# A change to a kernel

A Trainium2 kernel in raw Bass. Each change is traced through the code before it is run; then its result is given, and at the end why.

## The inputs

From the reference program:

~~~python
D_MODEL = 1024
BATCH = 1
SEQ = 128
DEPTH = 1
DEC_BATCH = 1
DEC_SEQ = 1024
PAST_LEN = 128
GRID_W = 64
ML_HEADS = 4
ML_DK = 128
ML_DV = 128
ML_WIDTH = ML_HEADS * ML_DV
HG_HEADS = 4
HG_DK = 128
HG_DV = 128
HG_WIDTH = HG_HEADS * HG_DV
AT_HEADS = 8
AT_KV_HEADS = 2
AT_GROUP = AT_HEADS // AT_KV_HEADS
AT_HD = 64
AT_WIDTH = AT_HEADS * AT_HD
N_BRANCH = 3
BRANCH_W = ML_WIDTH
FFN_HIDDEN = -(-8 * D_MODEL // (3 * 256)) * 256
CHUNK = 64
Q_BLOCK = 128
ROPE_THETA = 10000.0
EPS = 1e-6
IN_SIZES = (ML_HEADS * ML_DK, ML_HEADS * ML_DK, ML_WIDTH, ML_WIDTH, 2 * 2 * ML_HEADS,
            HG_HEADS * HG_DK, 2 * HG_HEADS * HG_DK, HG_WIDTH, HG_WIDTH,
            AT_HEADS * AT_HD, AT_KV_HEADS * AT_HD, AT_KV_HEADS * AT_HD, N_BRANCH * D_MODEL)
IN_COLS = 2 * ML_HEADS * ML_DK + 2 * ML_WIDTH + 4 * ML_HEADS + 3 * HG_HEADS * HG_DK + 2 * HG_WIDTH + (AT_HEADS + 2 * AT_KV_HEADS) * AT_HD + N_BRANCH * D_MODEL
~~~

The reference program's inputs, by name, type and shape:

~~~text
x_prompt: float32 [1, 128, 1024]
x_sample: float32 [1, 1024, 1024]
c: float32 [1, 1024]
cache_k: float32 [1, 1, 128, 2, 64]
cache_v: float32 [1, 1, 128, 2, 64]
state_ml_C: float32 [1, 1, 2, 4, 128, 128]
state_ml_n: float32 [1, 1, 2, 4, 128]
state_ml_m: float32 [1, 1, 2, 4]
state_hg_S: float32 [1, 1, 2, 4, 128, 128]
c_ctx: float32 [1024]
w_ada: float32 [1, 1024, 6144]
b_ada: float32 [1, 6144]
norm1_g: float32 [1, 1024]
norm2_g: float32 [1, 1024]
w_in: float32 [1, 1024, 8464]
ml_gate_b: float32 [1, 2, 2, 4]
ml_norm_g: float32 [1, 512]
hg_lb_logits: float32 [1, 2, 512]
hg_norm_g: float32 [1, 512]
q_norm_g: float32 [1, 64]
k_norm_g: float32 [1, 64]
w_branch: float32 [1, 3, 512, 1024]
w_out: float32 [1, 1024, 1024]
w_ffn_in: float32 [1, 1024, 5632]
w_ffn_out: float32 [1, 2816, 1024]
final_g: float32 [1024]
~~~

## The kernel

This version passes the check below. Parts that the changes do not touch are left out, as marked.

~~~python
from contextlib import ExitStack
import concourse.bass as bass
import numpy as np
from concourse import mybir
F32 = mybir.dt.float32
F32R = mybir.dt.float32r
I32 = mybir.dt.int32
BF16 = mybir.dt.bfloat16
ALU = mybir.AluOpType
ACT = mybir.ActivationFunctionType
AX = mybir.AxisListType
P = 128
D = 1024
KD = D // P
CTX, LAT = 128, 1024
T = CTX + LAT
NT = T // P
TH = T // 3
HEADS = 4
DK = 128
AH, KV, HD = 8, 2, 64
# ... lines 22 to 28 left out
UNIT = KD * HALF
NTB = 5
TLAST = 2 * P + 16
TW = NTB * 512 + TLAST
NFQ, NBG = 10, 12
GR = 32 + 4
# ... lines 35 to 37 left out
def three_passes(pe, out, lhs, rhs, first, last):
    for n, (a, b) in enumerate(HL):
        mm = pe.matmul(out, lhs[a], rhs[b], start=first and n == 0, stop=last and n == 2)
    return mm
# ... lines 42 to 52 left out
    def sb(self, name, shape, dt=F32):
        return self.stack.enter_context(self.nc.sbuf_tensor(f"{self.tag}_{name}", shape, dt))
    def sem(self, name):
        handle = self.nc.alloc_semaphore(f"{self.tag}_{name}")
        self.sems.append(handle)
        return handle
# ... lines 59 to 62 left out
        self.eng, self.sem, self.n = eng, sem, 0
# ... lines 64 to 79 left out
        mm = pe.matmul(g.ps[r, bank, :], g.sc[:, k, :], w[:, k, :], start=k < 4, stop=k >= KD - 4)
# ... lines 81 to 83 left out
        mm = pe.matmul(cols[:, 8 * b + 2 * t:8 * b + 2 * t + 2], row[:, t * P:t * P + P], g.sel[:], start=True, stop=True)
# ... lines 85 to 93 left out
def front(nc, g):
    io, ps = g.io, g.ps
    WL = 2 * P
    WK = WL + 16
    NR = 2
    GROUPS = ((0, 1), (1, 4), (5, 4))
    with Phase(nc, "prj") as ph:
# ... lines 101 to 107 left out
        raw = [ph.sb(f"raw{i}", [P, UNIT]) for i in range(NR)]
# ... lines 109 to 140 left out
        TB = NTB + 1
        NB = TB + NFQ
# ... lines 143 to 175 left out
            def put(n, x):
                for d in range(2):
                    sp.dma_start(g.gate_dram[:, 2 * n + d, :], x[32 * d:32 * d + HEADS, :]).then_inc(gout, 16)
# ... lines 179 to 450 left out
        def _(v):
# ... lines 452 to 483 left out
            def gates():
# ... lines 485 to 508 left out
                u, a, ws, wk, nm = gf, gi, keep, cum, m
                tiles = lambda x: x[:].rearrange("h (n p) -> h n p", p=P)
                wide = lambda x: x[:].unsqueeze(2).broadcast_to([GR, NT, P])
# ... lines 512 to 566 left out
class Gates:
    def __init__(self, g, ph, first, count, banks):
        self.g, self.first, self.count, self.banks = g, first, count, banks
        self.raw = [ph.sb(f"graw{i}", [P, KD, P]) for i in range(2)]
# ... lines 571 to 574 left out
        self.hi, self.lo, self.mm, self.ev = (ph.sem(n) for n in ("ghi", "glo", "gmm", "gev"))
# ... lines 576 to 607 left out
    def put(self, act, u):
        r = (self.first + u // 3) * P
        act.wait_ge(self.ev, u + 1)
        act.dma_start(self.g.bg_dram[r:r + P, u % 3 * TH:u % 3 * TH + TH], self.stage[u % 3][:]).then_inc(self.out[u % 3], 16)
    def store(self, act, n):
        for u in self._next("ACT", n, 3 * self.count):
            j, t = u // 3, u % 3
            act.wait_ge(self.mm, u + 1)
            if j:
                act.wait_ge(self.out[t], 16 * j)
            act.activation(self.stage[t][:], self.g.ps[:, self.banks[u % len(self.banks)], 0:TH], ACT.Copy).then_inc(self.ev, 1)
            if u:
                self.put(act, u - 1)
            if t == 2 and j + 2 < self.count:
                self.high(act, j + 2)
# ... lines 623 to 630 left out
def mlstm(nc, g):
    io, ps = g.io, g.ps
# ... lines 633 to 635 left out
    with Phase(nc, "mls") as ph:
# ... lines 637 to 656 left out
        sem = {n: ph.sem(n) for n in ("const", "r6", "wsl", "mol", "mask", "misc", "cols", "dx", "wsx", "qw", "smm", "pw",
                                      "kt", "kw", "cmm", "st", "omm", "dve", "y", "sq", "ss", "ms", "rstd", "yn", "ytm",
                                      "yte", "yout", "cout")}
# ... lines 660 to 663 left out
        def _(sp):
            gate = lambda h, lo, hi: g.gate_dram[h, lo:hi, :].rearrange("r t -> (r t)")
# ... lines 666 to 849 left out
                    act.wait_ge(sem["yout"], 16 * h)
# ... lines 851 to 853 left out
                act.dma_start(g.y_dram[h * P:h * P + P, :], yt[:]).then_inc(sem["yout"], 16)
# ... lines 855 to 861 left out
            act.wait_ge(sem["yout"], 16 * HEADS)
# ... lines 863 to 944 left out
def hgrn(nc, g):
    io, ps = g.io, g.ps
    LEVELS = 8
    OUT = (4, 5, 6)
    with Phase(nc, "hgr") as ph:
# ... lines 950 to 965 left out
        sem = {n: ph.sem(n) for n in ("const", "mask", "hfl", "gates", "ini", "lmm", "pc", "upd", "far", "diag", "ktm", "kte",
                                      "smm", "dve", "omm", "sq", "ss", "ms", "rstd", "yn", "ytm", "yte", "yout", "cout", "st")}
        gates = Gates(g, ph, 12, 12, (7,))
        block = ph.block()
        def taken(l, d):
# ... lines 971 to 978 left out
                    sp.wait_ge(sem["yout"], 16 * (h - 1))
# ... lines 980 to 1185 left out
                act.dma_start(g.y_dram[(HEADS + h) * P:(HEADS + h) * P + P, :], yt[:]).then_inc(sem["yout"], 16)
# ... lines 1187 to 1194 left out
            act.wait_ge(sem["yout"], 16 * HEADS)
        @block.vector
        def _(v):
# ... lines 1198 to 1206 left out
            def work(h):
# ... lines 1208 to 1212 left out
                def widen(l, d):
# ... lines 1214 to 1220 left out
                    wide = lambda b: t2[:, :, b:b + 1].broadcast_to([P, T // (2 * size), size])
# ... lines 1222 to 1289 left out
def attention(nc, g):
    io, ps = g.io, g.ps
# ... lines 1292 to 1294 left out
    G = AH // KV
    QS = HD ** -0.5
    with Phase(nc, "att") as ph:
# ... lines 1298 to 1316 left out
        qt = [ph.sb(f"qt{i}", [P, G * P], F32R) for i in range(KV)]
        qm = [ph.sb(f"qm{i}", [P, G * P], F32R) for i in range(KV)]
        prc, ptc = ph.sb("prc", [P, AH * P]), ph.sb("ptc", [P, AH * P])
        pt = [ph.sb(f"pt{i}", [P, G * P]) for i in range(3)]
        mx = ph.sb("mx", [P, 2])
        rs = ph.sb("rs", [P, KV, G])
# ... lines 1323 to 1330 stand in the diff
        SHIFTS = range(0, 3)
        use = lambda i, k: 2 + 5 * i + k
        @block.sync
        def _(sp):
            tok = lambda c, w: g.tok_dram[:, c:c + w].rearrange("(t p) v -> p t v", p=P)
            with nc.allow_non_contiguous_dma(reason="rows of 64 values"):
                sp.dma_start(kn[:].rearrange("p t h d -> p t (h d)"), tok(C_AK, KV * HD)).then_inc(sem["load"], 16)
# ... lines 1338 to 1353 stand in the diff
            sp.dma_start(g.outs["k"], kn[:, 0].rearrange("p h d -> p (h d)")).then_inc(sem["kout"], 16)
            sp.dma_start(g.outs["v"], g.tok_dram[0:CTX, C_AV:C_AV + KV * HD]).then_inc(sem["kout"], 16)
            with sp.Fori(0, 7) as i:
# ... lines 1357 to 1362 stand in the diff
            gp.memset(khalf[:], -0.5).then_inc(sem["const"], 1)
# ... lines 1364 to 1387 left out
        def turn_queries(pe, kv, bank):
            for a in range(G):
                mm = pe.transpose(ps[:, bank, a * P:a * P + P], qpart[kv][:, a, 1:H2].bitcast(F32), g.ident[:])
            return mm
        def turn_shifts(pe, kv, bank):
            for a in range(G):
                mm = pe.transpose(ps[0:H1, bank, a * P:a * P + P], qpart[kv][:, a, 0:H1].bitcast(F32), g.ident[:])
# ... lines 1395 to 1400 stand in the diff
                rows = (P, H1)[part]
                for kv in range(KV):
                    for t0, nt in ((0, 4), (4, 4), (8, 2)):
                        if n >= 6:
                            pe.wait_ge(sem["kte"], n - 5)
                        for t in range(nt):
                            mm = pe.transpose(ps[0:rows, n % 6, t * P:t * P + P],
# ... lines 1408 to 1429 stand in the diff
            for c in range(AH):
# ... lines 1431 to 1436 stand in the diff
            def shift_scores(n, kv, a):
                if not (isinstance(n, int) and n + a == 0):
                    pe.wait_ge(sem["mx"], 4 * n + a)
                for c in SHIFTS:
                    mm = pe.matmul(ps[:, c, 0:TH], qt[kv][:, a * P:a * P + P], kt[0][:, kv, c * TH:c * TH + TH],
                                   start=True, stop=True)
                mm.then_inc(sem["s1"], 1)
            def shifts(n, kv, u):
                pe.wait_ge(sem["nm"], 4 * n + 4)
                pe.wait_ge(sem["pte"], u)
                turn_shifts(pe, kv, PT).then_inc(sem["ptm"], 1)
            def scores(n, kv, j):
                pe.wait_ge(sem["ex"], 9 * n + j + 1)
                out, at = ps[:, ST + j % 3, :], slice(j * P, j * P + P)
                pe.matmul(out, kt[0][:, kv, at], qt[kv][:], start=True, stop=False)
                pe.matmul(out, kt[1][0:H1, kv, at], qm[kv][0:H1, :], start=False, stop=True).then_inc(sem["s2"], 1)
            def values(n, kv, j):
                pe.wait_ge(sem["ex"], 9 * n + j + 4)
                if j == 0:
                    pe.wait_ge(sem["on"], n + 1)
# ... lines 1457 to 1460 left out
                mm.then_inc(sem["pv"], 1)
            def output(u, i):
                pe.wait_ge(sem["on"], 2 * i + 1)
                pe.wait_ge(sem["pte"], u)
# ... lines 1465 to 1467 left out
                mm.then_inc(sem["ptm"], 1)
# ... lines 1469 to 1471 left out
                pe.wait_ge(sem["pte"], use(i, 0 if kv == 0 else 3))
                if more:
                    if kv == 0:
                        pe.wait_ge(sem["part"], 2 * i + 2)
                    else:
                        pe.wait_ge(sem["part"], 2 * i + 3)
# ... lines 1478 to 1483 left out
                            pe.wait_ge(sem["pte"], u + 1)
# ... lines 1485 to 1493 left out
            pe.sem_inc(sem["pv"], 3)
# ... lines 1495 to 1504 stand in the diff
            group(7, 0, True)
            group(7, 1, False)
# ... lines 1507 to 1533 stand in the diff
                act.wait_ge(sem["ptm"], u + 1)
                act.activation(qt[kv][:], ps[:, PT, :], ACT.Copy).then_inc(sem["pte"], 1)
            def shifts(u, kv):
                act.wait_ge(sem["ptm"], u + 1)
                act.activation(qm[kv][0:H1, :], ps[0:H1, PT, :], ACT.Copy).then_inc(sem["pte"], 1)
            def output(u, i):
                act.wait_ge(sem["ptm"], u + 1)
                act.wait_ge(sem["yout"], 16 * i + 16)
                act.activation(yt[:].rearrange("p t n -> p (t n)"), ps[:, PT, :], ACT.Copy).then_inc(sem["pte"], 1)
                act.wait_ge(sem["pte"], u + 1)
                act.dma_start(g.y_dram[2 * 4 * P:, bass.ds(i * P, P)].rearrange("(t p) n -> p t n", p=P), yt[:]).then_inc(sem["yout"], 16)
            def group(i, kv, more):
# ... lines 1546 to 1548 left out
                for j in range(NT):
                    act.wait_ge(sem["s2"], 9 * n + j + 1)
                    act.wait_ge(sem["pv"], 9 * n + j + 1)
# ... lines 1552 to 1561 stand in the diff
            group(7, 0, True)
# ... lines 1563 to 1568 stand in the diff
            wide = lambda x, n: x.unsqueeze(2).broadcast_to([P, n, HD])
# ... lines 1570 to 1576 left out
            gq = grow[:, 0, :].rearrange("p (d e) -> p d e", e=2)
# ... lines 1578 to 1583 stand in the diff
            v.sem_inc(sem["kpow"], 2)
# ... lines 1585 to 1607 left out
            def norm_b(n, table):
# ... lines 1609 to 1611 left out
                v.tensor_tensor(qn[:], q[:], wide(qrs[:], AH), ALU.mult).then_inc(sem["qd"], 1)
            def split(kv, done):
# ... lines 1614 to 1619 stand in the diff
            for kv in range(KV):
# ... lines 1621 to 1631 left out
            split(0, sem["part"])
            split(1, sem["part"])
# ... lines 1634 to 1643 left out
            v.sem_inc(sem["on"], 1)
            def shift(n, kv, a):
                v.wait_ge(sem["s1"], 4 * n + a + 1)
                v.tensor_reduce(mx[:, a % 2:a % 2 + 1], ps[:, 0:3, 0:TH], AX.XY, ALU.max).then_inc(sem["mx"], 1)
                v.wait_ge(sem["mx"], 4 * n + a + 1)
                v.tensor_scalar(qpart[kv][:, a, 0:1], mx[:, a % 2:a % 2 + 1], -1.0, None, ALU.mult).then_inc(sem["nm"], 1)
            def normed(n, kv):
                v.wait_ge(sem["pv"], 9 * n + 12)
                link(v.reciprocal(rs[:, kv], heads(OB)[:, :, HD]))
                v.tensor_tensor(yk[:, kv], heads(OB)[:, :, 0:HD], rs[:, kv].unsqueeze(2).broadcast_to([P, G, HD]),
                                ALU.mult).then_inc(sem["on"], 1)
            def ahead(kv):
                if kv == 0:
                    return
                v.wait_ge(sem["mlhi"], 6)
                for k in range(4):
                    v.tensor_tensor(g.ys0[:, 4 + k, :], g.ys0[:, 4 + k, :].bitcast(F32), g.ys0[:, k, :].bitcast(F32), ALU.subtract)
                for b in range(2):
                    v.tensor_tensor(g.wt[:, 2 + b, :], g.wraw[:, 2048 * b:2048 * b + 2048], g.wt[:, b, :].bitcast(F32), ALU.subtract)
# ... lines 1663 to 1667 left out
                            v.wait_ge(sem["ptm"], use(i, 0))
                        else:
                            v.wait_ge(sem["ptm"], use(i, 3))
                        split(kv, sem["part"])
# ... lines 1672 to 1689 left out
def blend(nc, g):
# ... lines 1691 to 1706 stand in the diff
        junk = free[:, 8 * D:9 * D]
        ss, ms, rstd = (ph.sb(n, [P, NT]) for n in ("ss", "ms", "rstd"))
# ... lines 1709 to 1714 stand in the diff
        x_out = [ph.sem(f"x_out{i}") for i in range(2)]
        y_hi, y_lo, w_hi, w_lo, wo_hi, wo_lo = (ph.sem(n) for n in ("y_hi", "y_lo", "w_hi", "w_lo", "wo_hi", "wo_lo"))
        mm_done, taken, bg_sig, summed, m_hi, m_lo = (ph.sem(n) for n in ("mm_done", "taken", "bg_sig", "summed", "m_hi", "m_lo"))
# ... lines 1718 to 1720 left out
        ahead, next_hi = ph.sem("ahead"), ph.sem("next_hi")
# ... lines 1722 to 1761 stand in the diff
                gp.wait_ge(pool, i + 2)
                gp.tensor_tensor(rstd[:, i:i + 1], ms[:, i:i + 1], half[:], ALU.pow).then_inc(rstd_done, 1)
# ... lines 1764 to 1788 stand in the diff
                        if t in (4, 7):
# ... lines 1790 to 1802 left out
            def square(i):
# ... lines 1804 to 1811 left out
                act.activation(xs[i % 2], x1[i % 2], ACT.Copy, scale=rstd[:, i:i + 1]).then_inc(xs_done, 1)
            def split(i):
                act.wait_ge(h_full, i + 1)
                act.activation(h[0][:, :, i * P:i * P + P], hm[i % 2][:], ACT.Copy).then_inc(h_hi, 1)
            for i in range(NT):
# ... lines 1817 to 1823 stand in the diff
            act.wait_ge(x_out[0], 16 * 5)
            act.wait_ge(x_out[1], 16 * 4)
        @block.vector
# ... lines 1827 to 1837 stand in the diff
                v.tensor_tensor(wo[k][1], quarter[k % 4], wo[k][0].bitcast(F32), ALU.subtract).then_inc(wo_lo, 1)
            def merged_lo(k):
                v.wait_ge(m_hi, k + 1)
# ... lines 1841 to 1856 stand in the diff
                        link(v.tensor_tensor(into, into, part[t % 2], ALU.add))
                    if n == 2:
                        v.tensor_tensor(into, into, part[t % 2], ALU.add).then_inc(summed, 1)
# ... lines 1860 to 1911 left out
            v.tensor_tensor(g.wt[:, 2, :], raw[0], g.wt[:, 0, :].bitcast(F32), ALU.subtract)
            modulated(NT - 1)
# ... lines 1914 to 1932 stand in the diff
                if i >= 2:
                    pe.wait_ge(scaled, i - 1)
                for k in range(KD):
                    mm = pe.transpose(ps[:, 4 + 2 * (i % 2) + k // 4, k % 4 * P:k % 4 * P + P], xs[i % 2][:, k * P:k * P + P],
                                      g.ident[:])
                mm.then_inc(turned, 1)
            pe.wait_ge(taken, 8 * NB)
# ... lines 1940 to 1953 left out
def ffn(nc, g):
    io, ps = g.io, g.ps
# ... lines 1956 to 1965 stand in the diff
        xp, junk = g.wtf[:, 0, D:2 * D], g.wtf[:, 2, D:2 * D]
# ... lines 1967 to 1969 left out
        w_in, o_in = ph.sem("w_in"), ph.sem("o_in")
        w_hi, w_lo, p_hi, p_lo, o_gated, o_hi, o_lo = (ph.sem(n) for n in ("w_hi", "w_lo", "p_hi", "p_lo", "o_gated", "o_hi", "o_lo"))
        gu_mm, silu, prod, a_hi, a_lo = (ph.sem(n) for n in ("gu_mm", "silu", "prod", "a_hi", "a_lo"))
        out_mm, added, cleared, x1_in, g2_in, last_in = (ph.sem(n) for n in ("out_mm", "added", "cleared", "x1_in", "g2_in", "last_in"))
        prompt, squared, rstd_done, y_done, y_out = (ph.sem(n) for n in ("prompt", "squared", "rstd_done", "y_done", "y_out"))
        GATE, UP, OUT = 0, 3, 6
        L, LS = NH - 1, 1
# ... lines 1977 to 1979 left out
        def _(sp):
            def load(j):
                sp.wait_ge(w_lo, j)
                sp.dma_start(raw, io["w_ffn_in"][bass.ds(j, 1)].rearrange("a p n -> (a p) n")).then_inc(w_in, 16)
            def load_out(j):
# ... lines 1985 to 1992 stand in the diff
            with sp.Fori(0, NH - 2) as i:
# ... lines 1994 to 1996 left out
            sp.dma_start(oraw, io["w_ffn_out"][L * P:L * P + P, :]).then_inc(o_in, 16)
            sp.wait_ge(w_lo, NH)
            sp.dma_start(g2p, g.gate_rows[0, D:2 * D].partition_broadcast(P)).then_inc(last_in, 16)
            sp.dma_start(fg, io["final_g"].partition_broadcast(P)).then_inc(last_in, 16)
            sp.wait_ge(gu_mm, 6 * L)
            sp.dma_start(xp, g.x1_dram[0:P, :]).then_inc(last_in, 16)
            for i in range(NT):
                sp.wait_ge(y_done, i + 1)
                dst = g.outs["y_sample"][i * P - P:i * P, :] if i else g.outs["y_prompt"]
# ... lines 2006 to 2080 left out
        def _(v):
            v.sem_inc(prod, 3)
            v.sem_inc(added, 2)
            def w_split(j, s, first=False):
                v.wait_ge(w_hi, j + 1)
                v.tensor_tensor(w[1][s].rearrange("p k n -> p (k n)"), raw1 if first else raw,
                                w[0][s].rearrange("p k n -> p (k n)").bitcast(F32), ALU.subtract).then_inc(w_lo, 1)
            def add(n, u, bank):
                dst = g.acc[:, u // 2, u % 2 * 512:u % 2 * 512 + 512]
                v.wait_ge(out_mm, n + u + 1)
                v.tensor_tensor(dst, dst, ps[:, bank, :], ALU.add).then_inc(added, 1)
# ... lines 2092 to 2094 left out
            def prompt_lo(j, s, hi, lo):
# ... lines 2096 to 2102 stand in the diff
            def times_up(j, t, n):
                r = slice(t * TH, t * TH + TH)
                v.wait_ge(gu_mm, 6 * j + n + 1)
                v.wait_ge(silu, 3 * j + t + 4)
                v.tensor_tensor(gate[:, r], gate[:, r], ps[:, UP + t, 0:TH], ALU.mult).then_inc(prod, 1)
            def a_split(j, s, t):
                r = slice(t * TH, t * TH + TH)
                v.wait_ge(a_hi, 3 * j + t + 1)
                v.tensor_tensor(a[1][s][:, r], gate[:, r], a[0][s][:, r].bitcast(F32), ALU.subtract).then_inc(a_lo, 1)
            def step(j, s, first=False):
# ... lines 2113 to 2121 left out
                for t in range(3):
# ... lines 2123 to 2126 left out
                    if not first:
# ... lines 2128 to 2134 stand in the diff
            with v.Fori(0, NH // 2 - 1) as i:
# ... lines 2136 to 2185 left out
        def _(pe):
            def out(j, s, us):
                for u in us:
# ... lines 2189 to 2196 left out
                    ws = [pw[0], pw[1]] if u < 2 else [x[s] for x in ow]
# ... lines 2198 to 2218 left out
            def last_out(u):
# ... lines 2220 to 2232 left out
                for j in (L - 1, L):
                    s = j % 2
                    ws = [x[s] for x in ow] if u >= 2 else pw if j < L else pw_last
# ... lines 2236 to 2252 left out
def build(nc, io, outs):
    with ExitStack() as stack:
        g = Core()
        g.io, g.outs = io, outs
        dram = lambda name, shape: nc.dram_tensor(name, shape, F32).ap()
        g.gate_rows = dram("gate_rows", [2, 2 * D])
        g.tok_dram = dram("tok_dram", [T, TW])
        g.feat_dram = dram("feat_dram", [NFQ * HALF, T])
        g.bg_dram = dram("bg_dram", [NBG * HALF, T])
        g.gate_dram = dram("gate_dram", [HEADS, 10, T])
# ... lines 2263 to 2268 stand in the diff
        g.mod = sb("mod", [P, 4, KD, 2])
# ... lines 2270 to 2282 left out
        with nc.sbuf_tensor("yf", [P, NT, D], F32) as g.yf:
            pass
        g.ys0 = sb("ys0", [P, KD, T], F32R)
        with nc.sbuf_tensor("wtf", [P, 4, UNIT], F32) as g.wtf:
            pass
        g.wt = sb("wt", [P, 4, UNIT], F32R)
        with nc.sbuf_tensor("wraw", [P, 2 * UNIT], F32) as g.wraw:
# ... lines 2290 to 2292 left out
        g.merged = sb("merged", [P, KD, T])
        with nc.sbuf_tensor("xf", [P, KD, T], F32) as g.xf:
            pass
        g.xb = sb("xb", [P, KD, T], F32R)
        with nc.sbuf_tensor("zf", [P, 6 * D + 5 * T], F32) as g.zf:
# ... lines 2298 to 2304 stand in the diff
    k, n = a.shape
    return np.ascontiguousarray(a.reshape(k // P, P, n // width, width).transpose(2, 1, 0, 3)
                                .reshape(n // width, P, k // P * width))
def lay_out(i):
    w_in = np.asarray(i["w_in"])[0]
# ... lines 2310 to 2318 left out
    wt = tok.reshape(2, 4, P, NTB, 512).transpose(3, 0, 2, 1, 4).reshape(2 * NTB, P, UNIT)
# ... lines 2320 to 2371 left out
def kernel(**inputs):
# ... lines 2373 to 2376 left out
    io = {name[3:]: nc.dram_tensor(name, a.shape, mybir.dt.from_np(a.dtype), kind="ExternalInput").ap()
          for name, a in arrays.items()}
    outs = {name: nc.dram_tensor(f"out_{name}", shape, F32, kind="ExternalOutput").ap() for name, shape in OUTS}
# ... lines 2380 to 2382 left out
    kv = (1, 1, CTX, KV, HD)
# ... lines 2384 to 2387 left out
~~~

## The check

Each version is built for the chip and then run in the instruction-level simulator with its race detector on. The run must end, and the outputs must be finite and agree with the reference within bounds. A version can fail by a data race, a semaphore race, a deadlock, NaN or inf, wrong values, a read of memory that it has not written, or a refusal by the build. The simulator fills memory that was never written with NaN and refuses most reads of bytes that still belong to an earlier tile.

## Change 1, to the kernel above

~~~diff
--- before.py
+++ after.py
@@ -1323,8 +1323,9 @@
         mxc, rsc = ph.sb("mxc", [P, AH]), ph.sb("rsc", [P, AH])
         y = ph.sb("y", [P, AH, HD])
         yt = ph.sb("yt", [P, 4, P])
+        b0st = [ph.sb(f"b0st{i}", [P, TH]) for i in range(3)]
         names = ("load qload const knd kpow kout ktm kte qd qpow rope cpart qtm qte csmm cmx cex cptm cpte comm cdone "
-                 "part s1 mx nm ptm pte s2 ex pv on yout kv dve mly mlw mlhi")
+                 "part s1 mx nm ptm pte s2 ex pv on yout kv dve mly mlw mlhi b0y b0w b0yh b0wh b0yl b0wl b0mm b0ev b0out")
         sem = {n: ph.sem(n) for n in names.split()}
         block = ph.block()
         PT, ST, OB = 3, 4, 7
@@ -1338,16 +1339,19 @@
                 sp.dma_start(kr[:, 8].rearrange("p h d -> p (h d)"), io["cache_k"]).then_inc(sem["load"], 16)
                 sp.dma_start(grow[:].rearrange("p a d -> p (a d)"), io["qk_g"].partition_broadcast(P)).then_inc(sem["load"], 16)
                 sp.dma_start(tab[:], io["rope"]).then_inc(sem["load"], 16)
+                for b in range(2):
+                    if b == 0:
+                        sp.dma_start(g.wraw[:, 0:2048], io["w_branch"][0]).then_inc(sem["b0w"], 16)
+                    else:
+                        for k in range(4):
+                            sp.dma_start(g.ys0[:, 4 + k, :].bitcast(F32), g.y_dram[k * P:k * P + P, :]).then_inc(sem["b0y"], 16)
+                        sp.dma_start(g.wraw[:, 2048:4096], io["w_branch"][1]).then_inc(sem["b0w"], 16)
                 sp.dma_start(q[:].rearrange("p h d -> p (h d)"), g.tok_dram[0:P, C_AQ:C_AQ + AH * HD]).then_inc(sem["qload"], 16)
                 for kv in range(KV):
                     src = g.tok_dram[:, C_AV + kv * HD:C_AV + kv * HD + HD]
                     sp.dma_start(va[:, 0:8, kv, 0:HD], src[CTX:T, :].rearrange("(t p) v -> p t v", p=P)).then_inc(sem["kv"], 16)
                     sp.dma_start(va[:, 9, kv, 0:HD], src[0:CTX, :]).then_inc(sem["kv"], 16)
                     sp.dma_start(va[:, 8, kv, 0:HD], io["cache_v"][:, kv * HD:kv * HD + HD]).then_inc(sem["kv"], 16)
-            for k in range(4):
-                sp.dma_start(g.ys0[:, 4 + k, :].bitcast(F32), g.y_dram[k * P:k * P + P, :]).then_inc(sem["mly"], 16)
-            for b in range(2):
-                sp.dma_start(g.wraw[:, 2048 * b:2048 * b + 2048], io["w_branch"][b]).then_inc(sem["mlw"], 16)
             sp.wait_ge(sem["qd"], 4)
             sp.dma_start(q[:].rearrange("p h d -> p (h d)"), g.tok_dram[P:2 * P, C_AQ:C_AQ + AH * HD]).then_inc(sem["qload"], 16)
             sp.wait_ge(sem["kpow"], 3)
@@ -1357,6 +1361,11 @@
                 sp.wait_ge(sem["qd"], 4 * i + 8)
                 sp.dma_start(q[:].rearrange("p h d -> p (h d)"),
                              g.tok_dram[bass.ds(i * P + 2 * P, P), C_AQ:C_AQ + AH * HD]).then_inc(sem["qload"], 16)
+            sp.wait_ge(sem["b0mm"], 24)
+            for k in range(4):
+                sp.dma_start(g.ys0[:, 4 + k, :].bitcast(F32), g.y_dram[(4 + k) * P:(5 + k) * P, :]).then_inc(sem["mly"], 16)
+            for b in range(2):
+                sp.dma_start(g.wraw[:, 2048 * b:2048 * b + 2048], io["w_branch"][2 + b]).then_inc(sem["mlw"], 16)
             sp.wait_ge(sem["kout"], 32)
         @block.gpsimd
         def _(gp):
@@ -1395,6 +1404,21 @@
             return mm
         @block.tensor
         def _(pe):
+            def branch(units):
+                for u in units:
+                    t, c = u // 3, u % 3
+                    if u == 0:
+                        pe.wait_ge(sem["b0yl"], 4)
+                    if u % 12 == 0:
+                        pe.wait_ge(sem["b0wl"], u // 12 + 1)
+                    if u >= 2:
+                        pe.wait_ge(sem["b0ev"], u - 1)
+                    ws = [g.wt[:, 2 * n + t // 4, :].rearrange("p (k n) -> p k n", k=4) for n in range(2)]
+                    for k in range(4):
+                        mm = three_passes(pe, ps[:, 6 + u % 2, 0:TH], [x[:, k, t % 4 * P:t % 4 * P + P] for x in ws],
+                                          [g.ys0[:, 4 * b + k, c * TH:c * TH + TH] for b in range(2)], k == 0, k == 3)
+                    mm.then_inc(sem["b0mm"], 1)
+            branch(range(0, 6))
             pe.wait_ge(sem["knd"], 6)
             n = 0
             for part in range(2):
@@ -1408,22 +1432,26 @@
                                               kpart[part][:, t0 + t, kv, :].bitcast(F32), g.ident[:])
                         mm.then_inc(sem["ktm"], 1)
                         n += 1
+            branch(range(6, 9))
             pe.wait_ge(sem["kte"], 12)
             pe.wait_ge(sem["cpart"], 2)
             for kv in range(KV):
                 turn_queries(pe, kv, kv)
                 mm = turn_shifts(pe, kv, 2 + kv)
             mm.then_inc(sem["qtm"], 1)
+            branch(range(9, 11))
             pe.wait_ge(sem["qte"], 4)
             for c in range(AH):
                 kv, at = c // G, slice(c % G * P, c % G * P + P)
                 pe.matmul(ps[:, 4 + kv, at], qt[kv][:, at], kt[0][:, kv, 9 * P:10 * P], start=True, stop=False)
                 mm = pe.matmul(ps[:, 4 + kv, at], qm[kv][0:H1, at], kt[1][0:H1, kv, 9 * P:10 * P], start=False, stop=True)
             mm.then_inc(sem["csmm"], 1)
+            branch(range(11, 14))
             pe.wait_ge(sem["cex"], 8)
             for c in range(AH):
-                mm = pe.transpose(ps[:, 6 + c // G, c % G * P:c % G * P + P], prc[:, c * P:c * P + P], g.ident[:])
+                mm = pe.transpose(ps[:, 2 + c // G, c % G * P:c % G * P + P], prc[:, c * P:c * P + P], g.ident[:])
             mm.then_inc(sem["cptm"], 1)
+            branch(range(14, 16))
             pe.wait_ge(sem["cpte"], 1)
             pe.wait_ge(sem["kv"], 96)
             pe.wait_ge(sem["const"], 3)
@@ -1431,6 +1459,7 @@
                 mm = pe.matmul(ps[:, c // G, c % G * H1:c % G * H1 + H1], ptc[:, c * P:c * P + P], va[:, 9, c // G, :],
                                start=True, stop=True)
             mm.then_inc(sem["comm"], 1)
+            branch(range(16, 18))
             def queries(u, kv):
                 pe.wait_ge(sem["pte"], u) if not (isinstance(u, int) and u == 0) else None
                 turn_queries(pe, kv, PT).then_inc(sem["ptm"], 1)
@@ -1495,10 +1524,14 @@
             pe.wait_ge(sem["cdone"], 1)
             pe.wait_ge(sem["part"], 1)
             queries(0, 0)
+            branch(range(18, 19))
             pe.wait_ge(sem["pte"], 1)
             for a in range(G):
                 shift_scores(0, 0, a)
+                branch(range(19 + a, 20 + a))
             shifts(0, 0, 1)
+            branch(range(23, 24))
+            pe.wait_ge(sem["b0ev"], 24)
             with pe.Fori(0, 7) as i:
                 group(i, 0, True)
                 group(i, 1, True)
@@ -1507,27 +1540,45 @@
             output(use(7, 3), 8)
         @block.scalar
         def _(act):
-            act.wait_ge(sem["mly"], 64)
+            def put(u):
+                t, c = u // 3, u % 3
+                act.wait_ge(sem["b0ev"], u + 1)
+                act.dma_start(g.b0_dram[t * P:t * P + P, c * TH:c * TH + TH], b0st[u % 3][:]).then_inc(sem["b0out"], 16)
+            def store(units):
+                for u in units:
+                    act.wait_ge(sem["b0mm"], u + 1)
+                    if u >= 3:
+                        act.wait_ge(sem["b0out"], 16 * (u - 2))
+                    act.activation(b0st[u % 3][:], ps[:, 6 + u % 2, 0:TH], ACT.Copy).then_inc(sem["b0ev"], 1)
+                    if u:
+                        put(u - 1)
+            act.wait_ge(sem["b0w"], 16)
+            act.activation(g.wt[:, 0, :], g.wraw[:, 0:2048], ACT.Copy).then_inc(sem["b0wh"], 1)
+            act.wait_ge(sem["b0y"], 64)
             for k in range(4):
-                act.activation(g.ys0[:, k, :], g.ys0[:, 4 + k, :].bitcast(F32), ACT.Copy).then_inc(sem["mlhi"], 1)
-            act.wait_ge(sem["mlw"], 32)
-            for b in range(2):
-                act.activation(g.wt[:, b, :], g.wraw[:, 2048 * b:2048 * b + 2048], ACT.Copy).then_inc(sem["mlhi"], 1)
+                act.activation(g.ys0[:, k, :], g.ys0[:, 4 + k, :].bitcast(F32), ACT.Copy).then_inc(sem["b0yh"], 1)
+            act.wait_ge(sem["b0w"], 32)
+            act.activation(g.wt[:, 1, :], g.wraw[:, 2048:4096], ACT.Copy).then_inc(sem["b0wh"], 1)
+            store(range(0, 6))
             for n in range(12):
                 act.wait_ge(sem["ktm"], n + 1)
                 part, kv, (t0, nt) = n // 6, n // 3 % 2, ((0, 4), (4, 4), (8, 2))[n % 3]
                 rows = (P, H1)[part]
                 act.activation(kt[part][0:rows, kv, t0 * P:(t0 + nt) * P], ps[0:rows, n % 6, 0:nt * P], ACT.Copy).then_inc(sem["kte"], 1)
+            store(range(6, 9))
             act.wait_ge(sem["qtm"], 1)
             for kv in range(KV):
                 act.activation(qt[kv][:], ps[:, kv, :], ACT.Copy).then_inc(sem["qte"], 1)
                 act.activation(qm[kv][0:H1, :], ps[0:H1, 2 + kv, :], ACT.Copy).then_inc(sem["qte"], 1)
+            store(range(9, 11))
             act.wait_ge(sem["cmx"], 1)
             for c in range(AH):
                 act.activation(prc[:, c * P:c * P + P], ps[:, 4 + c // G, c % G * P:c % G * P + P], ACT.Exp,
                                bias=mxc[:, c:c + 1], scale=QS).then_inc(sem["cex"], 1)
+            store(range(11, 14))
             act.wait_ge(sem["cptm"], 1)
-            act.activation(ptc[:].rearrange("p (a n) -> p a n", a=2), ps[:, 6:8, :], ACT.Copy).then_inc(sem["cpte"], 1)
+            act.activation(ptc[:].rearrange("p (a n) -> p a n", a=2), ps[:, 2:4, :], ACT.Copy).then_inc(sem["cpte"], 1)
+            store(range(14, 18))
             act.sem_inc(sem["ex"], 3)
             act.sem_inc(sem["yout"], 16)
             def queries(u, kv):
@@ -1552,10 +1603,27 @@
                     act.activation(pt[j % 3][:], ps[:, ST + j % 3, :], ACT.Exp, scale=QS).then_inc(sem["ex"], 1)
                     if j == 3 and kv == 0:
                         output(use(i, 1), i)
+                    if isinstance(i, int) and kv == 0 and j in (1, 4, 6, 7):
+                        ahead((1, 4, 6, 7).index(j))
+                    if isinstance(i, int) and kv == 1 and j in (1, 4):
+                        ahead(4 + j // 4)
                 if more:
                     shifts(use(i, 2 if kv == 0 else 4), 1 - kv)
+            def ahead(n):
+                if n == 0:
+                    act.wait_ge(sem["mly"], 64)
+                if n == 4:
+                    act.wait_ge(sem["mlw"], 32)
+                if n < 4:
+                    act.activation(g.ys0[:, n, :], g.ys0[:, 4 + n, :].bitcast(F32), ACT.Copy).then_inc(sem["mlhi"], 1)
+                else:
+                    b = n - 4
+                    act.activation(g.wt[:, b, :], g.wraw[:, 2048 * b:2048 * b + 2048], ACT.Copy).then_inc(sem["mlhi"], 1)
             queries(0, 0)
+            store(range(18, 23))
             shifts(1, 0)
+            store(range(23, 24))
+            put(23)
             with act.Fori(0, 7) as i:
                 group(i, 0, True)
                 group(i, 1, True)
@@ -1563,6 +1631,7 @@
             group(7, 1, False)
             output(use(7, 3), 8)
             act.wait_ge(sem["yout"], 16 * 10)
+            act.wait_ge(sem["b0out"], 16 * 24)
         @block.vector
         def _(v):
             link = Chain(v, sem["dve"])
@@ -1578,6 +1647,15 @@
             for c, (e, t) in enumerate(((0, 0), (1, 1), (0, 1), (1, 0))):
                 link(v.tensor_tensor(qtab[:, :, c, :], tab[:, :, t, :],
                                      gq[:, :, e].unsqueeze(1).broadcast_to([P, NT - 1, HD // 2]), ALU.mult))
+            def weight_lo(b):
+                v.wait_ge(sem["b0wh"], b + 1)
+                v.tensor_tensor(g.wt[:, 2 + b, :], g.wraw[:, 2048 * b:2048 * b + 2048], g.wt[:, b, :].bitcast(F32),
+                                ALU.subtract).then_inc(sem["b0wl"], 1)
+            weight_lo(0)
+            for k in range(4):
+                v.wait_ge(sem["b0yh"], k + 1)
+                v.tensor_tensor(g.ys0[:, 4 + k, :], g.ys0[:, 4 + k, :].bitcast(F32), g.ys0[:, k, :].bitcast(F32),
+                                ALU.subtract).then_inc(sem["b0yl"], 1)
             v.wait_ge(sem["kpow"], 1)
             link(v.tensor_tensor(flat(kn[:]), flat(kn[:]), wide(krs[:], NT * KV), ALU.mult))
             link(v.tensor_tensor(flat(kn[:]), flat(kn[:]), grow[:, 1, :].unsqueeze(1).broadcast_to([P, NT * KV, HD]), ALU.mult))
@@ -1614,6 +1692,7 @@
                 x = qr[:].rearrange("p (a k) d -> p k a d", k=KV)[:, kv]
                 link(v.tensor_copy(qpart[kv][:, :, 1:H1], x))
                 v.tensor_tensor(qpart[kv][:, :, H1:H2], x, qpart[kv][:, :, 1:H1].bitcast(F32), ALU.subtract).then_inc(done, 1)
+            weight_lo(1)
             norm_a(0)
             norm_b(0, None)
             v.wait_ge(sem["qd"], 4)
@@ -1691,16 +1770,20 @@
     io, ps = g.io, g.ps
     KB, NB = 4, 3
     with Phase(nc, "mrg") as ph:
-        ys = [g.ys0[:], g.zb[:, 0:8 * T].rearrange("p (k t) -> p k t", t=T)]
+        wide = g.zb[:, 0:8 * T].rearrange("p (k t) -> p k t", t=T)
+        ys = [None, g.ys0[:], wide]
+        spare = g.ys0[:].rearrange("p k t -> p (k t)")
         raw = [g.wraw[:, 2048 * s:2048 * s + 2048] for s in range(2)]
         quarter = [g.wraw[:, D * i:D * i + D] for i in range(4)]
         w = [[g.wt[:, 2 * n + s, :] for s in range(2)] for n in range(2)]
-        wo = [[g.zb[:, 2 * D * k + D * n:2 * D * k + D * n + D] for n in range(2)] for k in range(4)]
+        wo = [[spare[:, 2 * D * k + D * n:2 * D * k + D * n + D] for n in range(2)] for k in range(4)]
         wo += [[g.wt[:, 2 * n + (k - 4) // 2, k % 2 * D:k % 2 * D + D] for n in range(2)] for k in range(4, KD)]
         bg = [g.xf[:, i, :] for i in range(4)]
         part = [g.xf[:, 4 + i, :] for i in range(2)]
-        g1 = g.zf[:, 8 * D:10 * D].rearrange("p (a n) -> p a n", a=2)
-        h = [g.ys0, g.xb]
+        done = [g.xf[:, 6 + i, :] for i in range(2)]
+        g1 = g.zf[:, 8 * T:8 * T + 2 * D].rearrange("p (a n) -> p a n", a=2)
+        h = [wide, g.xb]
+        g.h = h
         free = g.merged[:].rearrange("p k t -> p (k t)")
         xin, x1, xs, hm = ([free[:, (2 * n + i) * D:(2 * n + i + 1) * D] for i in range(2)] for n in range(4))
         hm = [x.rearrange("p (k n) -> p k n", k=KD) for x in hm]
@@ -1709,6 +1792,7 @@
         half = ph.sb("half", [P, 1])
         y_in = [ph.sem(f"y_in{k}") for k in range(KB)]
         w_in = [ph.sem(f"w_in{i}") for i in range(2)]
+        done_in = [ph.sem(f"done_in{i}") for i in range(2)]
         bg_in = [ph.sem(f"bg_in{i}") for i in range(4)]
         wo_in = [ph.sem(f"wo_in{i}") for i in range(4)]
         x_in = [ph.sem(f"x_in{i}") for i in range(2)]
@@ -1722,40 +1806,39 @@
         block = ph.block()
         @block.sync
         def _(sp):
-            for n in (1, 2):
-                if n == 2:
-                    sp.wait_ge(mm_done, 8)
-                for k in range(KB):
-                    r = (KB * n + k) * P
-                    sp.dma_start(ys[n % 2][:, KB + k, :].bitcast(F32), g.y_dram[r:r + P, :]).then_inc(y_in[k], 16)
-                for s in range(2):
-                    if n == 2:
-                        sp.wait_ge(w_lo, s + 1)
-                    sp.dma_start(raw[s], io["w_branch"][2 * n + s]).then_inc(w_in[s], 16)
-            for k in range(KD):
-                sp.wait_ge(w_lo if k < 4 else wo_lo, 3 + k // 2 if k < 4 else k - 3)
-                sp.dma_start(quarter[k % 4], io["w_out"][k * P:k * P + P, :]).then_inc(wo_in[k % 4], 16)
-            sp.wait_ge(mm_done, 16)
+            for i in range(2):
+                sp.dma_start(done[i], g.b0_dram[i * P:i * P + P, :]).then_inc(done_in[i], 16)
+            for k in range(KB):
+                r = (2 * KB + k) * P
+                sp.dma_start(ys[2][:, KB + k, :].bitcast(F32), g.y_dram[r:r + P, :]).then_inc(y_in[k], 16)
+            for s in range(2):
+                sp.dma_start(raw[s], io["w_branch"][4 + s]).then_inc(w_in[s], 16)
             for who in range(2):
                 sp.dma_start(g1[:, who, :], g.gate_rows[who, 0:D].partition_broadcast(P)).then_inc(g_in, 16)
+            for i in range(2, 8):
+                sp.wait_ge(taken, 2 * i - 3)
+                sp.dma_start(done[i % 2], g.b0_dram[i * P:i * P + P, :]).then_inc(done_in[i % 2], 16)
+            for k in range(KD):
+                sp.wait_ge(w_lo if k < 4 else wo_lo, 1 + k // 2 if k < 4 else k - 3)
+                sp.dma_start(quarter[k % 4], io["w_out"][k * P:k * P + P, :]).then_inc(wo_in[k % 4], 16)
             sp.wait_ge(m_lo, KD)
             sp.dma_start(xin[0], io["x_prompt"]).then_inc(x_in[0], 16)
             sp.dma_start(xin[1], io["x_sample"][0:P, :]).then_inc(x_in[1], 16)
             sp.wait_ge(wo_lo, KD)
             for s in range(2):
                 sp.dma_start(raw[s], io["w_ffn_in"][s]).then_inc(ahead, 16)
-            sp.dma_start(g.zf[:, 5 * D + 5 * T:6 * D + 5 * T], io["w_ffn_out"][0:P, :]).then_inc(ahead, 16)
             for i in range(2, NT):
                 sp.wait_ge(x1_done, i - 1)
                 sp.dma_start(xin[i % 2], io["x_sample"][i * P - P:i * P, :]).then_inc(x_in[i % 2], 16)
-            sp.wait_ge(ahead, 48)
+            sp.wait_ge(ahead, 32)
         @block.gpsimd
         def _(gp):
             gp.memset(half[:], -0.5).then_inc(pool, 1)
             for n in range(8 * NB):
                 if n >= 4:
                     gp.wait_ge(taken, n - 3)
-                gp.dma_start(bg[n % 4], g.bg_dram[n * P:n * P + P, :]).then_inc(bg_in[n % 4], 16)
+                r = (n if n >= 16 else n // 2 + 8 * (n % 2)) * P
+                gp.dma_start(bg[n % 4], g.bg_dram[r:r + P, :]).then_inc(bg_in[n % 4], 16)
             for i in range(NT):
                 gp.wait_ge(squared, i + 1)
                 gp.tensor_scalar(ms[:, i:i + 1], ss[:, i:i + 1], 1.0 / D, EPS, ALU.mult, ALU.add).then_inc(pool, 1)
@@ -1764,25 +1847,30 @@
         @block.scalar
         def _(act):
             def branch_hi(n, k):
-                act.wait_ge(y_in[k], 16 * n)
-                act.activation(ys[n % 2][:, k, :], ys[n % 2][:, KB + k, :].bitcast(F32), ACT.Copy).then_inc(y_hi, 1)
+                act.wait_ge(y_in[k], 16)
+                act.activation(ys[n][:, k, :], ys[n][:, KB + k, :].bitcast(F32), ACT.Copy).then_inc(y_hi, 1)
             def weight_hi(n, s):
-                act.wait_ge(w_in[s], 16 * n)
-                act.wait_ge(mm_done, 8 * n + 4 * s - 4)
+                act.wait_ge(w_in[s], 16)
+                act.wait_ge(mm_done, 4 + 4 * s)
                 act.activation(w[0][s], raw[s], ACT.Copy).then_inc(w_hi, 1)
             def out_hi(k):
                 act.wait_ge(wo_in[k % 4], 16 * (k // 4) + 16)
-                act.wait_ge(mm_done, 16 if k < 4 else 20 if k < 6 else 24)
+                act.wait_ge(mm_done, 8 if k < 4 else 12 if k < 6 else 16)
                 act.activation(wo[k][0], quarter[k % 4], ACT.Copy).then_inc(wo_hi, 1)
             def merged_hi(k):
                 act.wait_ge(summed, k + 1)
-                act.wait_ge(mm_done, 24)
+                act.wait_ge(mm_done, 16)
                 act.activation(h[0][:, k, :], g.merged[:, k, :], ACT.Copy).then_inc(m_hi, 1)
-            for n in range(NB):
+            def gate(m):
+                act.wait_ge(bg_in[m % 4], 16 * (m // 4) + 16)
+                act.activation(bg[m % 4], bg[m % 4], ACT.Sigmoid).then_inc(bg_sig, 1)
+            for n in (1, 2):
                 for t in range(8):
-                    m = 8 * n + t
-                    act.wait_ge(bg_in[m % 4], 16 * (m // 4) + 16)
-                    act.activation(bg[m % 4], bg[m % 4], ACT.Sigmoid).then_inc(bg_sig, 1)
+                    if n == 1:
+                        gate(2 * t)
+                        gate(2 * t + 1)
+                    else:
+                        gate(16 + t)
                     if n < 2:
                         if t < 4:
                             branch_hi(n + 1, t)
@@ -1817,7 +1905,7 @@
                 square(i)
                 if i:
                     split(i - 1)
-            act.wait_ge(ahead, 48)
+            act.wait_ge(ahead, 32)
             act.wait_ge(o_mm, NT)
             act.activation(g.wt[:, 0, :], raw[0], ACT.Copy).then_inc(next_hi, 1)
             split(NT - 1)
@@ -1827,11 +1915,11 @@
         def _(v):
             link = Chain(v, dve)
             def branch_lo(n, k):
-                x = ys[n % 2]
-                v.wait_ge(y_hi, KB * (n - 1) + k + 1)
+                x = ys[n]
+                v.wait_ge(y_hi, k + 1)
                 v.tensor_tensor(x[:, KB + k, :], x[:, KB + k, :].bitcast(F32), x[:, k, :].bitcast(F32), ALU.subtract).then_inc(y_lo, 1)
             def weight_lo(n, s):
-                v.wait_ge(w_hi, 2 * (n - 1) + s + 1)
+                v.wait_ge(w_hi, s + 1)
                 v.tensor_tensor(w[1][s], raw[s], w[0][s].bitcast(F32), ALU.subtract).then_inc(w_lo, 1)
             def out_lo(k):
                 v.wait_ge(wo_hi, k + 1)
@@ -1841,16 +1929,19 @@
                 if k == 4:
                     v.wait_ge(summed, KD)
                 v.tensor_tensor(h[1][:, k, :], g.merged[:, k, :], h[0][:, k, :].bitcast(F32), ALU.subtract).then_inc(m_lo, 1)
-            for n in range(NB):
+            for n in (1, 2):
                 for t in range(8):
-                    m = 8 * n + t
-                    if n and t == 0:
-                        weight_lo(n, 1)
-                    v.wait_ge(mm_done, m + 1)
+                    if n == 2 and t == 0:
+                        weight_lo(2, 1)
+                    m = 2 * t + 1 if n == 1 else 16 + t
+                    into = g.merged[:, t, :]
+                    if n == 1:
+                        v.wait_ge(done_in[t % 2], 16 * (t // 2) + 16)
+                        v.wait_ge(bg_sig, m)
+                        v.tensor_tensor(into, done[t % 2], bg[(m - 1) % 4], ALU.mult).then_inc(taken, 1)
+                    v.wait_ge(mm_done, 8 * (n - 1) + t + 1)
                     v.wait_ge(bg_sig, m + 1)
-                    into = g.merged[:, t, :]
-                    dst = part[t % 2] if n else into
-                    v.tensor_tensor(dst.rearrange("p (a n) -> p a n", a=3), ps[:, 3 * (t % 2):3 * (t % 2) + 3, 0:TH],
+                    v.tensor_tensor(part[t % 2].rearrange("p (a n) -> p a n", a=3), ps[:, 3 * (t % 2):3 * (t % 2) + 3, 0:TH],
                                     bg[m % 4].rearrange("p (a n) -> p a n", a=3), ALU.mult).then_inc(taken, 1)
                     v.wait_ge(taken, m + 1)
                     if n == 1:
@@ -1914,19 +2005,19 @@
             split(NT - 1)
         @block.tensor
         def _(pe):
-            for m in range(8 * NB):
-                n, t, s = m // 8, m % 8, m % 8 // 4
-                if n and t == 0:
-                    pe.wait_ge(y_lo, KB * n)
-                if n and t % 4 == 0:
-                    pe.wait_ge(w_lo, 2 * (n - 1) + s + 1)
+            for m in range(16):
+                n, t, s = 1 + m // 8, m % 8, m % 8 // 4
+                if n == 2 and t == 0:
+                    pe.wait_ge(y_lo, KB)
+                if n == 2 and t % 4 == 0:
+                    pe.wait_ge(w_lo, s + 1)
                 if m >= 2:
-                    pe.wait_ge(taken, m - 1)
+                    pe.wait_ge(taken, 2 * m - 2 if m < 10 else m + 7)
                 ws = [x[s].rearrange("p (k n) -> p k n", k=KB) for x in w]
                 for c in range(3):
                     for k in range(KB):
                         mm = three_passes(pe, ps[:, 3 * (t % 2) + c, 0:TH], [x[:, k, t % 4 * P:t % 4 * P + P] for x in ws],
-                                          [ys[n % 2][:, KB * b + k, c * TH:(c + 1) * TH] for b in range(2)], k == 0, k == KB - 1)
+                                          [ys[n][:, KB * b + k, c * TH:(c + 1) * TH] for b in range(2)], k == 0, k == KB - 1)
                 mm.then_inc(mm_done, 1)
             def turn(i):
                 pe.wait_ge(xs_done, i + 1)
@@ -1956,10 +2047,11 @@
     with Phase(nc, "ffn") as ph:
         raw, raw1 = g.wraw[:, 0:UNIT], g.wraw[:, UNIT:2 * UNIT]
         w = [[g.wt[:, 2 * n + i, :].rearrange("p (k n) -> p k n", k=KD) for i in range(2)] for n in range(2)]
-        ow = [[g.zb[:, (2 * n + i) * D:(2 * n + i + 1) * D] for i in range(2)] for n in range(2)]
-        oraw, g2 = g.zf[:, 5 * D + 5 * T:6 * D + 5 * T], g.zf[:, 4 * D:5 * D]
-        gate = g.zf[:, 5 * D:5 * D + T]
-        a = [[g.zb[:, 5 * D + (2 * n + i + 1) * T:5 * D + (2 * n + i + 2) * T] for i in range(2)] for n in range(2)]
+        spare, spare_f = g.ys0[:].rearrange("p k t -> p (k t)"), g.yf[:].rearrange("p t d -> p (t d)")
+        a = [[spare[:, (2 * n + i) * T:(2 * n + i + 1) * T] for i in range(2)] for n in range(2)]
+        ow = [[spare[:, 4 * T + (2 * n + i) * D:4 * T + (2 * n + i + 1) * D] for i in range(2)] for n in range(2)]
+        gate, oraw = g.zf[:, 8 * T:9 * T], g.zf[:, 9 * T:9 * T + D]
+        g2 = [spare_f[:, 4 * T + 4 * D:8 * T], g.zf[:, 9 * T + D:9 * T + D + 512]]
         pw = [g.wrawr[:, UNIT + n * D:UNIT + n * D + D] for n in range(2)]
         pw_last = [g.wt[:, 2 * n, 0:D] for n in range(2)]
         fg, g2p = g.wraw[:, 0:D], g.wraw[:, D:2 * D]
@@ -1985,8 +2077,9 @@
                 sp.wait_ge(o_lo, j)
                 sp.dma_start(oraw, io["w_ffn_out"][bass.ds(j * P, P), :]).then_inc(o_in, 16)
             sp.sem_inc(w_in, 32)
-            sp.sem_inc(o_in, 16)
-            sp.dma_start(g2, g.gate_rows[1, D:2 * D].partition_broadcast(P)).then_inc(g2_in, 16)
+            sp.dma_start(oraw, io["w_ffn_out"][0:P, :]).then_inc(o_in, 16)
+            for n in range(2):
+                sp.dma_start(g2[n], g.gate_rows[1, D + 512 * n:D + 512 * n + 512].partition_broadcast(P)).then_inc(g2_in, 16)
             for i in range(0, LAT // P, 4):
                 sp.dma_start(g.acc[:, 1 + i:5 + i, :],
                              g.x1_dram[P + i * P:P + (i + 4) * P, :].rearrange("(t p) d -> p t d", p=P)).then_inc(x1_in, 16)
@@ -2096,7 +2189,8 @@
                 v.wait_ge(p_hi, j + 1)
                 v.tensor_tensor(lo, oraw, hi.bitcast(F32), ALU.subtract).then_inc(p_lo, 1)
                 v.wait_ge(p_lo, j + 1)
-                v.tensor_tensor(oraw, oraw, g2, ALU.mult).then_inc(o_gated, 1)
+                v.tensor_tensor(oraw[:, 0:512], oraw[:, 0:512], g2[0], ALU.mult)
+                v.tensor_tensor(oraw[:, 512:D], oraw[:, 512:D], g2[1], ALU.mult).then_inc(o_gated, 1)
             def out_lo(j, s):
                 v.wait_ge(o_hi, j + 1)
                 v.tensor_tensor(ow[1][s], oraw, ow[0][s].bitcast(F32), ALU.subtract).then_inc(o_lo, 1)
@@ -2128,7 +2222,7 @@
                         adds(j - 1, range(u + 2, u + 3))
                     a_split(j, s, t)
             v.sem_inc(w_lo, 1)
-            v.wait_ge(g2_in, 16)
+            v.wait_ge(g2_in, 32)
             step(0, 0, first=True)
             v.wait_ge(cleared, 1)
             v.wait_ge(x1_in, 32)
@@ -2263,6 +2357,7 @@
         g.decay_dram = dram("decay_dram", [HEADS, 2, NT])
         g.y_dram = dram("y_dram", [3 * 4 * P, T])
         g.x1_dram = dram("x1_dram", [T, D])
+        g.b0_dram = dram("b0_dram", [KD * P, T])
         sb = lambda n, s, d=F32: stack.enter_context(nc.sbuf_tensor(n, s, d))
         g.ps = stack.enter_context(nc.psum_tensor("ps", [P, 8, 512], F32))
         g.ident = sb("ident", [P, P])
@@ -2298,7 +2393,6 @@
             pass
         g.zb = sb("zb", [P, 6 * D + 5 * T], F32R)
         blend(nc, g)
-        g.h = [g.ys0, g.xb]
         g.acc = g.merged[:].rearrange("p k t -> p (k t)").rearrange("p (t d) -> p t d", d=D)
         ffn(nc, g)
 def units(a, width):
~~~

### Trace

1. Hunks in order.
 - Attention names: `b0st0..2`, [P, 384] F32, and nine semaphores `b0y … b0out`.
 - Attention sync: early loads of `w_branch[0]`, four y rows, `w_branch[1]` into `wraw` and `ys0[4..7]`. The branch-1 loads (`mly`, `mlw`) move behind `b0mm` 24.
 - Attention tensor: 24 `branch` units on banks 6 and 7, interleaved with the old work. The prompt transposes move from banks 6, 7 to 2, 3.
 - Attention scalar: `store`/`put` to `g.b0_dram`; the hi parts of branch 0 early; `ahead` in group 7 for branch 1.
 - Attention vector: `weight_lo` and y lo parts.
 - blend: `ys`, `wo`, `g1`, `h` moved; `done` and `done_in` added; two matmul branches instead of three; gate order and counts redone.
 - ffn: `a`, `ow`, `gate`, `oraw`, `g2` moved; `g2_in` 32.
 - build: `b0_dram` added, `g.h` set inside blend.

2. Layout. UNIT is 2048 words by the `wraw` slices, and `ys0` holds 8T = 9216 words, as does `yf`. In ffn `a` takes 0:4608, `ow` 4608:8704, and `g2[0]` 8704:9216, so `ys0` is filled exactly. In `zf` (6D+5T = 11904), `gate` is 9216:10368, `oraw` 10368:11392, `g2[1]` 11392:11904. This is also exact. `h[0]`, the first 9216 words of `zb`, ends where `gate` starts. Closed. `b0st` adds 4608 bytes per partition; the total cannot be formed from the printed lines.

3. PSUM in attention. Do banks 6 and 7 meet another user? K transposes use `n % 6`, queries 0–3, `csmm` 4 and 5, prompt transposes now 2 and 3, prompt outputs 0 and 1. Banks 2 and 3 were read by `qm` copies counted in `qte`, which tensor waits to 4 before `csmm`. In the later main loop the scores and values use 4–7, and `pe.wait_ge(sem["b0ev"], 24)` stands before `Fori`. Within the units, u ≥ 2 waits `b0ev` u−1, so u = 2 waits for unit 0's copy of bank 6. u = 23 waits 22, which is unit 21's copy of bank 7. Closed.

4. Branch operands. Unit 0 waits `b0yl` 4 and `b0wl` 1; unit 12 waits `b0wl` 2. `t // 4` picks `wt[0]`/`wt[2]` for units 0–11 and `wt[1]`/`wt[3]` for 12–23. These slices are what scalar and `weight_lo` write. Scalar produces `b0wh` 2 before any `store`, so vector's `weight_lo(1)` does not hang on the units. No cycle appears between tensor, scalar and vector here.

5. Early weight loads on sync: `sp.dma_start(g.wraw[:, 0:2048], io["w_branch"][0]).then_inc(sem["b0w"], 16)`, then four y rows on `b0y`, then `w_branch[1]` on the same `b0w`. No sync wait stands between the first and the last of these six. Scalar begins with `act.wait_ge(sem["b0w"], 16)` and copies `wraw[:, 0:2048]` at once. Can 16 come from something other than the first load? Both loads may be in flight before scalar reads the value. The Trainium skill's DMA page says a semaphore is raised by up to 16 engines that finish separately, and that two DMAs in flight sharing one semaphore can satisfy a wait before the earlier one has landed. It also says that completion on one issuing engine is not FIFO. So `b0w` ≥ 16 can be met by increments of the `w_branch[1]` load, and nothing in the code orders that load after the wait. The y loads between them only delay its issue. The suspicion stands.

6. The other new counts of that kind. `b0y` is waited only at 64, its full sum: sound. `mly` 64 and `mlw` 32 are full sums. `b0mm`, `b0ev`, `b0wl` and `b0yl` each have one engine as producer and count its instructions.

7. `b0out`: `put(u)` increments it by 16 for each of three stage buffers. Trips of `store`: u = 1 issues put(0), u = 2 issues put(1), u = 3 waits `b0out` ≥ 16 and then overwrites `b0st[0]`. At that wait put(0) and put(1) may both be in flight, so 16 may consist partly of put(1)'s increments while put(0) still reads `b0st[0]`. At u = 12 the wait is 160 while put(10) may be in flight beside put(9). At u = 23 the wait is 336, with puts 20 and 21 possibly in flight. The wait is ambiguous at nearly every trip. `Gates` has `self.out[u % 3]` with `16 * j` for the same three-stage rotation, one semaphore per stage; here there is only one. A second instance of the same fault.

8. Late reload. Sync waits `b0mm` 24 before rewriting `ys0[4..7]` and `wraw`. Every matmul is then done, and each required its lo part, so vector has finished reading both buffers. Scalar's final `ahead` in group 7 waits `mly` 64 and then `mlw` 32, so it overwrites hi parts only after the units. The vector call site of `ahead` is left out.

9. blend gate counts. For n = 1 each t raises `taken` twice: t = 0 gives 1 and 2, t = 7 gives 15 and 16; n = 2 gives 17 to 24. Tensor m = 2 waits 2, m = 9 waits 16, m = 10 waits 17: each is the read of the same three banks two units before. `done` tile i waits 2i−3; i = 2 waits 1, the product with tile 0, and i = 7 waits 11, the product with tile 5. The bg row is `n // 2 + 8 * (n % 2)`: n = 0 is row block 0, n = 1 block 8, n = 15 block 15. This matches `bg[(m - 1) % 4]` for branch 0 and `bg[m % 4]` for branch 1. `done_in`, `bg_in`, `w_in` and `y_in` are per slot or waited with one load outstanding: sound.

10. blend reuse. `wo[0..3]` goes into `ys0` after `mm_done` 8, the last matmul on branch 1. `wt` slices follow 12 and 16. `merged_hi` writes `zb` after 16, the last matmul on it. `quarter` reloads wait `w_lo` 1 for k = 0, 1 and 2 for k = 2, 3. Sound. `b0_dram` is complete by `act.wait_ge(sem["b0out"], 16 * 24)`, a full sum.

11. ffn. `oraw` is loaded by sync itself, so dropping `sem_inc(o_in, 16)` and the `ahead` third load agree (48 to 32). `g2_in` 32 covers both halves. The two in-place gate multiplies touch disjoint halves, in order on one engine, and the second increments `o_gated`; whether a completion count on the second covers the first rests on the vector queue being strict FIFO, which the skill's PSUM page states. Closed.

12. Weighing. Layout, banks and the blend counts hold. The fault met first is `wait_ge(sem["b0w"], 16)` in scalar's first instructions, with two loads outstanding on `b0w`; the `b0out` wait at u = 3 follows with the same defect. The ambiguity is in the code on every schedule, though stale data would appear only on some. A detector of ambiguous waits should name the semaphore; the data race behind it is the less likely label. The forecast is a semaphore race.

Verdict before the run: it fails with a semaphore race (chance of passing: 9 in 100).

### Result

The version failed with a semaphore race.

~~~text
SemaphoreRace: Activation (I-12344) waits for semaphore $138 att_b0w >= 16, which can be met by SP (I-11280) (incremented it to 16) and also by SP (I-11285) (incremented it to 32): on hardware the wait may pass after either.
~~~

## Trying a fix

Step 5 holds. Activation I-12344 is scalar's `wait_ge(sem["b0w"], 16)`; SP I-11280 is likely the `w_branch[0]` load, bringing 16, and I-11285, five instructions later, the `w_branch[1]` load, bringing 32. Separate semaphores are needed; step 7's `b0out` needs one per stage.

~~~diff
--- before.py
+++ after.py
@@ -1326,5 +1326,6 @@
         b0st = [ph.sb(f"b0st{i}", [P, TH]) for i in range(3)]
         names = ("load qload const knd kpow kout ktm kte qd qpow rope cpart qtm qte csmm cmx cex cptm cpte comm cdone "
-                 "part s1 mx nm ptm pte s2 ex pv on yout kv dve mly mlw mlhi b0y b0w b0yh b0wh b0yl b0wl b0mm b0ev b0out")
+                 "part s1 mx nm ptm pte s2 ex pv on yout kv dve mly mlw mlhi b0y b0w b0w1 b0yh b0wh b0yl b0wl b0mm b0ev "
+                 "b0out0 b0out1 b0out2")
         sem = {n: ph.sem(n) for n in names.split()}
         block = ph.block()
@@ -1346,5 +1347,5 @@
                         for k in range(4):
                             sp.dma_start(g.ys0[:, 4 + k, :].bitcast(F32), g.y_dram[k * P:k * P + P, :]).then_inc(sem["b0y"], 16)
-                        sp.dma_start(g.wraw[:, 2048:4096], io["w_branch"][1]).then_inc(sem["b0w"], 16)
+                        sp.dma_start(g.wraw[:, 2048:4096], io["w_branch"][1]).then_inc(sem["b0w1"], 16)
                 sp.dma_start(q[:].rearrange("p h d -> p (h d)"), g.tok_dram[0:P, C_AQ:C_AQ + AH * HD]).then_inc(sem["qload"], 16)
                 for kv in range(KV):
@@ -1544,10 +1545,10 @@
                 t, c = u // 3, u % 3
                 act.wait_ge(sem["b0ev"], u + 1)
-                act.dma_start(g.b0_dram[t * P:t * P + P, c * TH:c * TH + TH], b0st[u % 3][:]).then_inc(sem["b0out"], 16)
+                act.dma_start(g.b0_dram[t * P:t * P + P, c * TH:c * TH + TH], b0st[u % 3][:]).then_inc(sem[f"b0out{u % 3}"], 16)
             def store(units):
                 for u in units:
                     act.wait_ge(sem["b0mm"], u + 1)
                     if u >= 3:
-                        act.wait_ge(sem["b0out"], 16 * (u - 2))
+                        act.wait_ge(sem[f"b0out{u % 3}"], 16 * (u // 3))
                     act.activation(b0st[u % 3][:], ps[:, 6 + u % 2, 0:TH], ACT.Copy).then_inc(sem["b0ev"], 1)
                     if u:
@@ -1558,5 +1559,5 @@
             for k in range(4):
                 act.activation(g.ys0[:, k, :], g.ys0[:, 4 + k, :].bitcast(F32), ACT.Copy).then_inc(sem["b0yh"], 1)
-            act.wait_ge(sem["b0w"], 32)
+            act.wait_ge(sem["b0w1"], 16)
             act.activation(g.wt[:, 1, :], g.wraw[:, 2048:4096], ACT.Copy).then_inc(sem["b0wh"], 1)
             store(range(0, 6))
@@ -1632,5 +1633,6 @@
             output(use(7, 3), 8)
             act.wait_ge(sem["yout"], 16 * 10)
-            act.wait_ge(sem["b0out"], 16 * 24)
+            for i in range(3):
+                act.wait_ge(sem[f"b0out{i}"], 16 * 8)
         @block.vector
         def _(v):
~~~

Each weight load now has its own full count of 16. Unit u waits for u // 3 earlier stores of its own stage; the next store there follows that wait, and each stage ends at 128 after eight stores. Three more semaphores are needed, likely within the limit. The main risk is a second fault in the moved buffers or in left-out call sites, hidden until now; the printed counts show none. Chance of passing: 80 in 100.

The patched version passed the check.

The passing run confirms that the patched version builds and ends without a race or wrong values; it was not run on a chip. The patch cures the fault: each partial count is replaced by everything issued so far on its own semaphore, and no wait is added between the DMAs, so the prefetch and the three-stage rotation stay. It costs three semaphores. The `b0out` hunk was not run alone, so its need is argued from the code rather than shown.

## Why change 1 failed

The rule that decides the case: among DMA increments on one semaphore, one that a wait does not count is harmless only if it is ordered after the wait or after the increments that the wait counted. The second weight load is ordered after neither. The Trainium skill's DMA page gives the reason: a load runs on up to 16 engines that finish independently, so two in flight can fill one count together.

Before the change, scalar waited for `mlw` 32, the full sum of both weight loads, before it read either half.

A chip could be harmed too: the skill reports stale partitions measured on trn2 in this pattern, and here scalar could copy stale `wraw` words into `wt`. That harm was not run for this kernel.

The trace in hindsight. The forecast was right, and step 5 decided it; the result settles its doubt. The counts of step 7 hold on a recount: 16 at u = 3, 160 at u = 12 and 336 at u = 23.

The message does not name step 7's second fault, and the check stopped at the first one.

Step 2 could not form the space total and step 8 left the vector call site of `ahead` open. The patched version keeps both as they were and passes, which settles them for the check.

To carry over. When a change prefetches several DMAs without waits between them, check every wait for a partial sum: if a later load on the same semaphore may already be in flight, give each its own semaphore, let the wait ask for the full sum, or order the later load after the wait or after the increments that the wait counts.
